# A change to a kernel

A Trainium2 kernel in raw Bass. Each change is traced through the code before it is run; then its result is given, and at the end why.

## The inputs

From the reference program:

~~~python
D_MODEL = 1024
BATCH = 1
SEQ = 1024
DEPTH = 1
CHUNK = 64
Q_BLOCK = 128
RET_HEADS = 4
RET_DK = 128
RET_DV = 256
RET_QK = RET_HEADS * RET_DK
RET_V = RET_HEADS * RET_DV
FOX_HEADS = 8
FOX_DH = 128
FOX_W = FOX_HEADS * FOX_DH
D_FF = (((8 * D_MODEL + 2) // 3 + 255) // 256) * 256
ROPE_THETA = 10000.0
EPS = 1e-6
SPLIT = (RET_QK, RET_QK, RET_V, RET_V, FOX_W, FOX_W, FOX_W, FOX_HEADS, D_MODEL, D_MODEL)
D_IN = 2 * RET_QK + 2 * RET_V + 3 * FOX_W + FOX_HEADS + 2 * D_MODEL
kernel_name = "hybrid_retention_fox_gated_block"
_drawn_inputs = setup_inputs
def setup_inputs(seed: int = 0) -> dict:
    key = jax.random.key(seed)
    ks = jax.random.split(key, 16)
    f32 = jnp.float32
    L, D = DEPTH, D_MODEL
    nrm = lambda k, shape, fan: jax.random.normal(k, shape, f32) * (fan ** -0.5)
    return {
        "x": jax.random.normal(ks[0], (BATCH, SEQ, D), f32),
        "c": jax.random.normal(ks[1], (BATCH, D), f32),
        "ada_w": nrm(ks[2], (L, D, 6 * D), D) * 0.5,
        "ada_b": 0.01 * jax.random.normal(ks[3], (L, 6 * D), f32),
        "norm1_w": 1.0 + 0.01 * jax.random.normal(ks[4], (L, D), f32),
        "w_in": nrm(ks[5], (L, D, D_IN), D),
        "b_f": 1.0 + 3.0 * jax.random.uniform(ks[6], (L, FOX_HEADS), f32),
        "ret_proj": nrm(ks[7], (L, RET_V, D), RET_V),
        "fox_proj": nrm(ks[8], (L, FOX_W, D), FOX_W),
        "w_out": nrm(ks[9], (L, D, D), D),
        "norm2_w": 1.0 + 0.01 * jax.random.normal(ks[10], (L, D), f32),
        "w_gate": nrm(ks[11], (L, D, D_FF), D),
        "w_up": nrm(ks[12], (L, D, D_FF), D),
        "w_down": nrm(ks[13], (L, D_FF, D), D_FF),
        "norm_f_w": 1.0 + 0.01 * jax.random.normal(ks[14], (D,), f32),
    }
def setup_inputs(seed=0):
    import zlib
    import numpy as np
    out = dict(_drawn_inputs(seed))
    spreads = {}
    factors = {'ada_b': 5.68, 'norm1_w': 8.0, 'norm2_w': 8.0, 'norm_f_w': 5.761}
    for name, (base, spread) in spreads.items():
        noise = np.random.default_rng([zlib.crc32(name.encode()), seed]).standard_normal(out[name].shape)
        drawn = base * np.exp(spread * noise) if base else spread * noise
        out[name] = __import__('jax').numpy.asarray(drawn.astype(out[name].dtype))
    for name, factor in factors.items():
        out[name] = (out[name] * factor).astype(out[name].dtype)
    return out
~~~

## The kernel

This version passes the check below. Parts that the changes do not touch are left out, as marked.

~~~python
import concourse.bass as bass
from concourse import mybir
from contextlib import ExitStack
import numpy as np
F32 = mybir.dt.float32
F32R = mybir.dt.float32r
ALU = mybir.AluOpType
ACT = mybir.ActivationFunctionType
P = 128
D = 1024
S = 1024
KT = D // P
TT = S // P
HALF = 512
RH, DK, DV, CHUNK = 4, 128, 256, 64
FH, DH = 8, 128
# ... lines 17 to 34 left out
RC = P + 4
def host_constants():
# ... lines 37 to 41 left out
    ident = np.eye(P)
# ... lines 43 to 54 left out
    mats = np.concatenate([ident, causal], 1)
    return {k: np.ascontiguousarray(v, dtype=np.float32)
            for k, v in {"mats": mats, "rope": rope.reshape(P, 2 * S), "ret": ret}.items()}
def hybrid_block(nc, x, c, ada_w, ada_b, norm1_w, w_in, b_f, ret_proj, fox_proj, w_out, norm2_w,
# ... lines 59 to 76 left out
    with ctx:
# ... lines 78 to 83 left out
        ps = ctx.enter_context(nc.psum_tensor("ps", [P, 8, HALF], F32))
        ident_f = sb("ident_f", [P, P])
        ident = ident_f[:, :]
        identR = sb("identR", [P, P], F32R)
# ... lines 88 to 177 left out
        kst = sb("kst", [P, 2, 2, S], F32R, st)
        vt_ro = sb("vt_ro", [P, 2048], F32, st)
        rv2 = sb("rv2", [P, 2, TT, DV], F32R, st)
        kd2 = sb("kd2", [P, 2, TT, DK], F32R, st)
        rm = sb("rm", [P, 2, HALF], F32, st)
# ... lines 183 to 187 left out
        rc = sb("rc", [P, RC], F32, st)
# ... lines 189 to 250 left out
        r_job, r_sw, r_m, r_chain, r_rot, r_hi, r_qk = (
            sem(f"r_{k}") for k in ("job", "sw", "m", "chain", "rot", "hi", "qk"))
        r_v, r_g, r_sc, r_st, r_sthi, r_stlo = (sem(f"r_{k}") for k in ("v", "g", "sc", "st", "sthi", "stlo"))
        r_tr, r_trhi, r_trlo = (sem(f"r_{k}") for k in ("tr", "trhi", "trlo"))
# ... lines 255 to 257 left out
        r_rtr, r_ym, r_yhi, r_ylo, r_pj, r_acc = (sem(f"r_{k}") for k in ("rtr", "ym", "yhi", "ylo", "pj", "acc"))
# ... lines 259 to 283 left out
        u_sum, u_hi, u_rdy, u_used, h_tr, h_mdd, h_mda = r_sw, r_m, r_chain, r_rot, r_hi, r_qk, r_v
        AFTER_QK = 4 * RH
        h_sum, h_hi, h_lo, x_sum = r_sc, r_st, r_sthi, r_stlo
        AFTER_ST = 2 * RH
        x_hi, x_lo = r_tr, r_trhi
# ... lines 289 to 299 left out
        def may_follow(turn):
            return not isinstance(turn, int) or turn > 0
# ... lines 302 to 314 left out
        def turn_order(first):
            return (0, 2, 1, 3) if first else range(4)
# ... lines 317 to 400 left out
        def _(sp):
            sp.dma_start(cvec[:, :], c).then_inc(s_cvec, 16)
            sp.dma_start(ident, k_mats[:, 0:P]).then_inc(s_const, 16)
# ... lines 404 to 426 left out
            def load(src, base, j, it=0, per=0, cols=True):
                n = base + j
                slot, turn = slot_turn(base, j - 2, it, per)
                if not isinstance(turn, int) or n >= 2:
# ... lines 431 to 468 left out
            def wd_load(m):
                src = wdown[ds(m * 2 * P, 2 * P), :].rearrange("(e p) d -> p e d", p=P)
                if not isinstance(m, int) or m > 0:
# ... lines 472 to 715 left out
            for t in POOL_ROWS:
                pool.wait_ge(n_r, TT + t + 1)
                pool.tensor_scalar(macc[:, t, :], resid[:, t, :], stat[:, 3, t:t + 1], None, ALU.mult).then_inc(n_xp, 1)
            pool.wait_ge(h_lo, H_ALL - 1)
            gate_up_units(1, (1,))
            for p in range(2, FT):
                gate_up_units(p)
        @block.tensor
        def _(pe):
            def mm(o, l, r, start, stop):
                return pe.matmul(o, l, r, start=start, stop=stop)
            def product(o, l, r, start, stop):
                mm(o, l[0], r[0], start, False)
                mm(o, l[0], r[1], False, False)
                return mm(o, l[1], r[0], False, stop)
            def pair(buf, cols):
                return buf[:, 0, cols], buf[:, 1, cols]
            def blk(t):
                return slice(t * P, (t + 1) * P)
            def job_part(bank, place, half, m0, m1):
                for m in range(m0, m1):
                    k, which = m // 3, m % 3
                    w = w_split[:, place[0], int(which == 2), blk(k)]
                    a = hT[:, int(which == 1), k, half * HALF:(half + 1) * HALF]
                    last = mm(ps[:, bank, :], w, a, m == 0, m == 23)
                return last
            def job_end(last, half, place, s):
                last.then_inc(s if half == 0 else w_used[place[0]], 1)
            def job(bank, place, half, s):
                if half == 0:
                    pe.wait_ge(w_ready[place[0]], place[1] + 1)
                job_end(job_part(bank, place, half, 0, 24), half, place, s)
            def norm_transposes(n, units):
                for u in units:
                    half, k = norm_unit(u)
                    if k == 0:
                        pe.wait_ge(n_xn, TT * n + 4 * half + 4)
                    if u >= 4:
                        pe.wait_ge(n_tmp[u % 2], 8 * n + u // 2 - 1)
                    for b in range(4):
                        last = pe.transpose(ps[:, 4 + u % 4, blk(b)], macc[:, 4 * half + b, blk(k)], ident)
                    last.then_inc(n_tr, 1)
            def first_jobs(places):
                for place in places:
                    pe.wait_ge(w_ready[place[0]], place[1] + 1)
                for half in range(2):
                    for k in range(KT):
                        if half == 0:
                            norm_transposes(0, [KT + k])
                        if k % 2 == 0:
                            pe.wait_ge(n_lo, 4 * half + k // 2 + 1)
                        last = [job_part(2 * j + half, places[j], half, 3 * k, 3 * k + 3) for j in range(2)]
                    for j in range(2):
                        job_end(last[j], half, places[j], r_job)
            pe.wait_ge(s_const, 80)
            pe.wait_ge(s_identr, 3)
            def vectors(n):
                pe.wait_ge(s_aused, (n + 1) * KT)
                for b in range(KT):
                    at = ada_cols(n * KT).start + b * P
                    last = mm(ps[:, n, b:b + 1], ada_acc[:, at:at + P], ones[:, :], True, True)
                last.then_inc(s_mod, 1)
            vectors(0)
            norm_transposes(0, range(4))
            vectors(1)
            norm_transposes(0, range(4, KT))
            def later_vectors():
                pe.wait_ge(s_aused, AUSED + 2 * KT)
                pe.wait_ge(r_state, 7)
                pe.wait_ge(r_ro, 8)
                pe.wait_ge(r_g, 4)
                for b in range(KT, 3 * KT):
                    mm(ps[:, 0, b:b + 1], ada_acc2[:, b // 16, blk(b % 16)], ones[:, :], True, True)
                for r, at in enumerate((0, D)):
                    for q in range(2):
                        last = mm(ps[0:1, 4 + 2 * r + q, :], ones[:, :],
                                  ada_acc2[:, r, at + q * HALF:at + (q + 1) * HALF], True, True)
                last.then_inc(s_mod, 1)
# ... lines 794 to 799 stand in the diff
                def ret_job(j, half):
                    u = 2 * j + half
                    if u < 2:
                        pe.wait_ge(r_g, h * 4)
                    elif u < 6:
                        pe.wait_ge(r_m, h * 4 + (2 * u - 7 if first else u - 1))
                    elif u < 10:
                        pe.wait_ge(r_v, h * 4 + u - 5)
                    else:
                        pe.wait_ge(r_g, h * 4 + u - 9)
                    job(u % 2, place[j], half, r_job)
# ... lines 811 to 816 stand in the diff
                for j in (1, 2):
# ... lines 818 to 823 stand in the diff
                    for b in range(4):
                        t = 4 * q + b
                        last = product(ps[:, 2 + q, blk(b)], pair(kst[:, 0], blk(t)), pair(rq2, blk(t)), True, True)
# ... lines 827 to 846 stand in the diff
                def added(b):
                    if b == 0:
                        pe.wait_ge(r_trlo, h * 6 + 6)
                        pe.wait_ge(r_acc, h * 16)
                    if b >= 2:
                        pe.wait_ge(r_state, h * 7 + b - 1)
                    product(ps[:, 4 + b % 2, 0:DV], pair(kd2[:, :, b], slice(0, DK)),
                            pair(rv2[:, :, b], slice(0, DV)), True, True).then_inc(r_inc, 1)
                def output(b):
                    if b == 0:
                        pe.wait_ge(r_stlo, h * 2 + 2)
                    if b >= 2:
                        pe.wait_ge(r_ro, h * 8 + b - 1)
                    o = ps[:, 6 + b % 2, 0:DV]
                    last = product(o, pair(kst[:, 1], blk(b)), pair(rv2[:, :, b], slice(0, DV)), True, b == 0)
                    if b > 0:
                        pe.wait_ge(r_stalo, h * 7 + b)
                        last = product(o, pair(rq2, blk(b)), pair(state2[:, (b - 1) % 3], slice(0, DV)), False, True)
                    last.then_inc(r_out, 1)
                job_part(0, place[4], 0, 10, 15)
                added(0)
                added(1)
                job_end(job_part(0, place[4], 0, 15, 24), 0, place[4], r_job)
                output(0)
                output(1)
                added(2)
                added(3)
                ret_job(4, 1)
                output(2)
                output(3)
                added(4)
                added(5)
                pe.wait_ge(w_ready[place[5][0]], place[5][1] + 1)
                pe.wait_ge(r_g, h * 4 + 1)
                job_part(0, place[5], 0, 0, 16)
                output(4)
                output(5)
                added(6)
                job_end(job_part(0, place[5], 0, 16, 24), 0, place[5], r_job)
                output(6)
                output(7)
                pe.wait_ge(r_g, h * 4 + 2)
                job_part(1, place[5], 1, 0, 18)
                for u in range(4):
                    q, e = u // 2, u % 2
                    if e == 0:
                        pe.wait_ge(r_ron, h * 2 + q + 1)
                    if u >= 2:
                        pe.wait_ge(r_ym, h * 4 + u - 1)
                    for b in range(4):
                        last = pe.transpose(ps[:, 2 + e, blk(b)], ro[:, 4 * q + b, blk(e)], ident)
                    last.then_inc(r_rtr, 1)
                    if u == 1:
                        job_end(job_part(1, place[5], 1, 18, 24), 1, place[5], None)
                if first:
                    later_vectors()
                pe.wait_ge(w_ready[following[0]], following[1] + 1)
                pe.wait_ge(r_g, h * 4 + 3)
                if first:
                    pe.wait_ge(s_modT, 3)
                job_part(0, following, 0, 0, BEGUN)
                for slot, turn in place[6:]:
                    pe.wait_ge(w_ready[slot], turn + 1)
                for u in range(16):
                    q, k = u // KT, u % KT
                    if k == 0:
                        pe.wait_ge(r_ylo, h * 4 + 2 * q + 2)
                    if first and u == 0:
                        pe.wait_ge(s_row, 4)
                    if u >= 4:
                        pe.wait_ge(r_acc, h * 16 + u - 3)
                    for e in range(2):
                        slot = place[6 + e][0]
                        last = product(ps[:, 4 + u % 4, :], pair(w_split[:, slot], blk(k)),
                                       pair(kst[:, e], slice(q * HALF, (q + 1) * HALF)), e == 0, e == 1)
                        if u == 15:
                            last.then_inc(w_used[slot], 1)
                    if u < 15:
# ... lines 925 to 940 left out
            pe.wait_ge(r_acc, 16 * RH)
            steps = [(0, s) for s in range(4)] + [(1, s) for s in range(8)]
            def fox_head(base, h, more):
# ... lines 944 to 947 left out
                def v_transposes(q):
                    pe.wait_ge(a_v, h * 2 + q + 1)
                    for b in range(4):
                        last = pe.transpose(ps[:, 6 + q, blk(b)], fvT[:, blk(4 * q + b)], ident)
# ... lines 952 to 979 left out
                for t in range(TT):
# ... lines 981 to 993 left out
                    for seg in range(0, n, HALF):
                        w = min(HALF, n - seg)
                        last = product(ps[:, 2 + seg // HALF, 0:w], pair(fq2, blk(t)),
                                       pair(fk2, slice(seg, seg + w)), True, True)
                    last.then_inc(a_s, 1)
                def p_transposes(n):
# ... lines 1000 to 1004 left out
                    for t in range(max(4 * g, s), 4 * g + 4):
                        at = (t * (t + 1) // 2 + s) * P
                        last = pe.transpose(ps[:, 4 + n % 2, blk(t - 4 * g)], probs[:, at:at + P], ident)
# ... lines 1008 to 1025 left out
                for u in range(16):
# ... lines 1027 to 1031 left out
                    last = product(ps[:, 2 + u % 4, :], pair(w_split[:, slot], blk(k)),
# ... lines 1033 to 1039 left out
            def pair_stage(base, pairs, s, bread):
                def first(e, which, i, place):
                    for half in range(2):
                        n = 4 * i + 2 * e + half
                        if not (isinstance(i, int) and i == 0 and e == 0):
                            pe.wait_ge(s["ga"] if which == 0 else bread, n - 1)
                        job(2 * which + half, place, half, s["job"])
                def second(i, places):
                    def part(u, e):
                        t, q = u // 2, u % 2
                        slot = places[e][0]
                        last = product(ps[:, 4 + u % 4, :], pair(f2_of(i, e), blk(t)),
# ... lines 1052 to 1058 left out
                    for u in range(4):
                        pe.wait_ge(s["acc"], 16 * i + u - 2 if isinstance(i, int) and i > 0 else 16 * i + 1)
# ... lines 1061 to 1071 left out
                for j in range(4):
                    if j > 0:
                        first(j // 2, j % 2, 0, slot_turn(base, j))
                def later(p, base, j0, it=0, per=0):
                    place = [slot_turn(base, j0 + j, it, per) for j in range(PAIR_TILES)]
                    if p == pairs - 1:
                        for j in range(4):
                            first(j // 2, j % 2, p, place[j])
                        second(p - 1, place[4:6])
                        return
                    first(0, 0, p, place[0])
                    second(p - 1, place[1:3])
                    first(0, 1, p, place[3])
                    first(1, 0, p, place[4])
                    first(1, 1, p, place[5])
# ... lines 1087 to 1095 left out
            def gate_up_part(bank, n, u, k, begin=True):
                w = wu[:, n % RING]
                return passes(ps[:, bank, :], (w[:, 0, blk(k)], w[:, 1, blk(k)]),
                              (act_q[u][:, 0, k, :], act_q[u][:, 1, k, :]), k, KT // 2 - 1, begin)
            def row_transposes(th, d):
# ... lines 1101 to 1116 left out
                for b in range(4):
                    last = pe.transpose(ps[:, bank, blk(b)], macc[:, 4 * th + b, blk(d)], ident)
# ... lines 1119 to 1153 left out
            for c, (m0, n_m) in enumerate(CHUNKS):
                for l in range(Q7):
# ... lines 1156 to 1160 left out
                    for b in range(4):
# ... lines 1162 to 1176 left out
                        for m in range(n_m):
                            if m0 + m == LAST:
                                unit = (kept_hi(l)[:, blk(b)], kept_lo(l)[:, blk(b)])
                            else:
                                unit = (da[g % 3][:, m, 0, blk(b)], da[g % 3][:, m, 1, blk(b)])
# ... lines 1182 to 1185 left out
        def _(act):
            def half_of(buf, half):
                return buf[:, half * HALF:(half + 1) * HALF]
            def unit_wait(s, count, half, place):
                if half == 0:
                    act.wait_ge(s, count)
                else:
                    act.wait_ge(w_used[place[0]], place[1] + 1)
            def norm_rows(n, rows, xn, ready=None, scale=True, skip=()):
                for t in range(TT + 2):
                    if t < TT:
                        if ready:
                            ready(t)
                        act.activation(xn[:, t, :], rows[:, t, :], ACT.Square,
                                       accum_out=stat[:, 0, t:t + 1]).then_inc(n_sq, 1)
                    if 0 <= t - 1 < TT:
                        act.wait_ge(n_ms, n * TT + t)
                        act.activation(stat[:, 2, t - 1:t], stat[:, 1, t - 1:t], ACT.Sqrt).then_inc(n_rt, 1)
                    if t >= 2 and scale and t - 2 not in skip:
                        act.wait_ge(n_r, n * TT + t - 1)
                        act.activation(xn[:, t - 2, :], rows[:, t - 2, :], ACT.Copy,
                                       scale=stat[:, 3, t - 2:t - 1]).then_inc(n_xn, 1)
            def norm_hi():
                act.wait_ge(s_amul, 1)
                act.wait_ge(s_modT, 2)
                for u in range(1, 16, 2):
                    k = norm_unit(u)[1]
                    act.wait_ge(n_tr, u + 1)
                    act.activation(turned(u), ps[:, 4 + u % 4, :].rearrange("p (b c) -> p b c", c=P), ACT.Identity,
                                   scale=amul[:, k:k + 1], bias=modT[:, k:k + 1]).then_inc(n_tmp[1], 1)
                    act.wait_ge(n_tmp[0], u // 2 + 1)
                    act.wait_ge(n_tmp[1], u // 2 + 1)
                    act.activation(split_pair(0, u // 2), turned_pair(u // 2), ACT.Copy).then_inc(n_hi, 1)
            for i in range(4):
                act.dma_start(resid0[:, 2 * i:2 * i + 2, :], x_v[:, 2 * i:2 * i + 2, :]).then_inc(s_x[i], 16)
            act.wait_ge(s_cvec, 16)
            act.activation(cact[:, :], cvec[:, :], ACT.Silu).then_inc(s_cact, 1)
            act.wait_ge(s_identr, 2)
            def x_rows(t):
                if t % 2 == 0:
                    act.wait_ge(s_x[t // 2], 16)
            norm_rows(0, resid0, macc, x_rows)
            act.dma_start(rope[:, :, :], k_rope.rearrange("p (a s) -> p a s", a=2)).then_inc(r_const, 16)
            act.dma_start(rc[:, :], k_ret[0]).then_inc(r_const, 16)
            norm_hi()
            def ret_head(h, first):
                place = [slot_turn(T_RET, j, h, RET_TILES) for j in range(RET_TILES)]
                def ret_wait(j, half):
                    unit_wait(r_job, h * 6 + j + 1, half, place[j])
                def v_copy(j):
                    for half in range(2):
                        ret_wait(j, half)
                        act.activation(half_of(vT[:, j - 2], half), ps[:, half, :], ACT.Copy).then_inc(r_v, 1)
                def gate(e, half):
                    ret_wait(4 + e, half)
                    act.activation(half_of(gT[:, e], half), ps[:, half, :], ACT.Silu).then_inc(r_g, 1)
                def state_hi(b):
                    act.wait_ge(r_state, h * 7 + b + 1)
                    if b >= 3:
                        act.wait_ge(r_out, h * 8 + b - 1)
                    act.activation(state2[:, b % 3, 0, :], state, ACT.Copy).then_inc(r_stahi, 1)
                def out_copy(b):
                    act.wait_ge(r_out, h * 8 + b + 1)
                    act.activation(ro[:, b, :], ps[:, 6 + b % 2, 0:DV], ACT.Copy).then_inc(r_ro, 1)
                    act.wait_ge(r_ro, h * 8 + b + 1)
                    act.activation(junk, ro[:, b, :], ACT.Square,
                                   accum_out=rss[:, 0, b:b + 1]).then_inc(r_ss, 1)
                act.wait_ge(r_const, 32 + h * 16)
                for i, u in enumerate(turn_order(first)):
                    j, half = u // 2, u % 2
                    ret_wait(j, half)
                    act.wait_ge(r_rot, h * 4 + i)
                    bank = 2 + half if first and u >= 2 else half
                    act.activation(rsw[0:P // 2, :], ps[P // 2:P, bank, :], ACT.Copy)
                    act.activation(rsw[P // 2:P, :], ps[0:P // 2, bank, :], ACT.Copy).then_inc(r_sw, 1)
                    act.wait_ge(r_rot, h * 4 + i + 1)
                    dst = rq2[:, 0, :] if j == 0 else kst[:, 0, 0, :]
# ... lines 1263 to 1276 stand in the diff
                    act.activation(rv2[:, 0, 4 * q:4 * q + 4, e * P:(e + 1) * P],
                                   ps[:, 2 + q, :].rearrange("p (b d) -> p b d", d=P), ACT.Copy).then_inc(r_trhi, 1)
                state_hi(0)
                state_hi(1)
                gate(0, 0)
                out_copy(0)
                out_copy(1)
                state_hi(2)
                state_hi(3)
                gate(0, 1)
                out_copy(2)
                out_copy(3)
                state_hi(4)
                state_hi(5)
                out_copy(4)
                out_copy(5)
                state_hi(6)
                gate(1, 0)
                out_copy(6)
                out_copy(7)
                act.wait_ge(r_ms, h + 1)
                act.activation(rss[:, 2, :], rss[:, 1, :], ACT.Sqrt).then_inc(r_rt, 1)
                for u in range(4):
                    q, e = u // 2, u % 2
                    if u == 2:
                        gate(1, 1)
                    act.wait_ge(r_ym, h * 4 + u + 1)
                    act.activation(half_of(kst[:, e, 0], q), rm[:, u % 2, :], ACT.Copy).then_inc(r_yhi, 1)
                if first:
                    act.wait_ge(s_row, 4)
                    act.dma_start(g_rows.rearrange("(o a) b -> o (a b)", o=1), grows).then_inc(s_rowout, 16)
                act.dma_start(rc[:, :], k_ret[ds(h + 1, 1)].rearrange("o p c -> p (o c)")).then_inc(r_const, 16)
            act.wait_ge(n_lo, 8)
            ret_head(0, True)
            with act.Fori(0, RH - 1) as i:
                ret_head(i + 1, False)
            act.wait_ge(r_const, 32 + 16 * RH)
            act.wait_ge(r_acc, 16 * RH)
            act.dma_start(ret_merge, macc[:, :, :].rearrange("p k s -> p (k s)")).then_inc(r_spill, 16)
            place = [slot_turn(T_FF, j) for j in range(3)]
            for half in range(2):
                unit_wait(g_job, 1, half, place[0])
                act.activation(half_of(fz[:, 0], half), ps[0:FH, half, :], ACT.Identity,
                               bias=bf[:, 0:1]).then_inc(g_z, 1)
            act.wait_ge(g_z, 2)
            act.activation(fz[:, 1, :], fz[:, 0, :], ACT.Abs).then_inc(g_abs, 1)
            act.wait_ge(g_abs, 1)
            act.activation(fz[:, 2, :], fz[:, 1, :], ACT.Exp, scale=-1.0).then_inc(g_exp, 1)
            act.wait_ge(g_exp, 1)
            act.activation(fz[:, 1, :], fz[:, 2, :], ACT.Ln, bias=1.0).then_inc(g_ln, 1)
            def qk_hi(n, base_count, job_count, p_of):
                j, half = n // 2, n % 2
                unit_wait(a_job, job_count + j, half, p_of[j])
                act.activation(half_of((fq2, fk2)[j][:, 0], half), ps[:, half, :], ACT.Copy,
                               scale=DH ** -0.5 if j == 0 else 1.0).then_inc(a_qkhi, 1)
            for n in range(4):
                qk_hi(n, 0, 1, place[1:])
            act.wait_ge(g_scan, SCANNED)
            act.dma_start(negf_rows, fcum).then_inc(g_store, 16)
            act.wait_ge(g_store, 16)
            act.dma_start(negf[:, :], negf_rows[0:1, :].partition_broadcast(P)).then_inc(a_nf, 16)
            def fox_head(base, h, more):
                per = FOX_TILES
                p_v = slot_turn(base, 0, h, per)
                p_next = [slot_turn(base, 1 + j, h, per) for j in range(2)]
                def v_copy(half):
                    unit_wait(a_job, h * 3 + 3, half, p_v)
                    act.activation(half_of(fvT, half), ps[:, half, :], ACT.Copy).then_inc(a_v, 1)
                def v_hi(q):
                    act.wait_ge(a_tr, h * 2 + q + 1)
                    act.activation(fv2[:, 0, 4 * q:4 * q + 4, :],
                                   ps[:, 6 + q, :].rearrange("p (b d) -> p b d", d=P), ACT.Copy).then_inc(a_vhi, 1)
                for t in range(TT):
                    if t >= 6:
                        v_hi(t - 6)
                    act.wait_ge(a_neg, h * 8 + t + 1)
                    at = t * (t + 1) // 2 * P
# ... lines 1354 to 1360 left out
                def y_hi(g):
                    act.wait_ge(a_pv, h * 12 + (4, 12)[g])
                    act.activation(half_of(fy2[:, 0], g), ps[:, 6 + g, :], ACT.Copy).then_inc(a_yhi, 1)
                for n, (g, s) in enumerate([(0, s) for s in range(4)] + [(1, s) for s in range(8)]):
# ... lines 1365 to 1368 left out
                    act.activation(pT2[:, n % 3, 0, c0:], ps[:, 4 + n % 2, c0:], ACT.Copy).then_inc(a_pthi, 1)
# ... lines 1370 to 1397 left out
            def hi_part(i, e, half, s):
                act.wait_ge(s["f"], 4 * i + 2 * e + half + 1)
                act.activation(half_of(f2_of(i, e)[:, 0], half), fin[:, half, :], ACT.Copy).then_inc(s["hi"], 1)
            def weight_hi(n):
# ... lines 1402 to 1422 left out
                act.activation(wu[:, n % RING, 0, :], src, ACT.Copy).then_inc(u_hi, 1)
            def pair_act(base, pairs, s, body, before):
                first = [slot_turn(base, j) for j in range(4)]
                body(base, 0, 0, first[0:2], s)
                body(base, 0, 1, first[2:4], s)
# ... lines 1428 to 1454 left out
            def mod_block(d):
                act.wait_ge(h_tr, AFTER_QK + KT + d + 1)
                act.activation(macc[:, 4:8, d * P:(d + 1) * P], ps[:, 4 + d % 4, :].rearrange("p (b c) -> p b c", c=P),
                               ACT.Identity, scale=amul[:, d:d + 1],
                               bias=modT[:, 3 * KT + d:3 * KT + d + 1]).then_inc(h_mda, 1)
            def unit_hi(u):
                for kp in range(2):
# ... lines 1462 to 1467 left out
                    act.activation(unit_part(u, 0, kp), by_k(unit_source(u, kp)), ACT.Copy).then_inc(h_hi, 1)
# ... lines 1469 to 1482 left out
            def f_hi(m, l):
# ... lines 1484 to 1491 left out
                if m == LAST:
# ... lines 1493 to 1498 left out
                    act.activation(kept_hi(l), src, ACT.Copy).then_inc(x_hi, 1)
# ... lines 1500 to 1503 left out
                act.activation(fu[:, e % 3, 0, :], src, ACT.Copy).then_inc(x_hi, 1)
            def down_hi(g):
# ... lines 1506 to 1514 left out
                act.activation(db[g % 3][:, 0, 0:n_m], dr[g % 4][:, 0:n_m], ACT.Copy).then_inc(d_hi, 1)
            act.wait_ge(h_lo, H_ALL)
            act.wait_ge(u_used, AFTER_QK + PLACE[1] + 1)
            act.activation(snap[:, 0, :], ps[:, 0, :], ACT.Copy).then_inc(c_snap, 1)
            act.activation(snap[:, 1, :], ps[:, 1, :], ACT.Copy).then_inc(c_snap, 1)
# ... lines 1520 to 1523 left out
            for p in range(1, FT):
# ... lines 1525 to 1527 left out
                def snapshot(i, bank, u):
                    act.wait_ge(u_used, AFTER_QK + Q7 * p + u + 1)
                    act.activation(snap[:, i, :], ps[:, bank, :], ACT.Copy).then_inc(c_snap, 1)
# ... lines 1531 to 1578 left out
            for c in range(len(CHUNKS)):
                for l in range(Q7):
                    g = Q7 * c + l
                    if l == 0:
# ... lines 1583 to 1587 left out
                        for b in range(4):
                            act.wait_ge(d_pj, AFTER_OUT + 4 * g + b + 1)
                            act.activation(dn1[:, b, :], ps[:, bank_of(c, l, b), :], ACT.Copy).then_inc(d_copy, 1)
# ... lines 1591 to 1600 left out
            def square(dst, src, at):
                return act.activation(dst, src, ACT.Square, scale=D ** -0.5, accum_out=at)
# ... lines 1603 to 1620 left out
        def _(dve):
# ... lines 1622 to 1637 left out
                dve.reciprocal(stat[:, 3, t:t + 1], stat[:, 2, t:t + 1]).then_inc(n_r, 1)
            def norm_steps(n, t, final=None):
                if 0 <= t - 1 < TT:
                    mean(n, t - 1)
                if 0 <= t - 2 < TT:
                    inverse(n, t - 2)
                if final and 0 <= t - 3 < TT:
                    final(t - 3)
            def modulate():
                def lo_pair(i):
                    dve.wait_ge(n_hi, i + 1)
                    lo(split_pair(1, i), turned_pair(i), split_pair(0, i)).then_inc(n_lo, 1)
                dve.wait_ge(s_amul, 1)
                dve.wait_ge(s_modT, 2)
                for u in range(0, 16, 2):
                    k = norm_unit(u)[1]
                    dve.wait_ge(n_tr, u + 1)
                    dve.tensor_scalar(turned(u), ps[:, 4 + u % 4, :].rearrange("p (b c) -> p b c", c=P), amul[:, k:k + 1],
                                      modT[:, k:k + 1], ALU.mult, ALU.add).then_inc(n_tmp[0], 1)
                    if u >= 2:
                        lo_pair(u // 2 - 1)
                lo_pair(7)
            dve.wait_ge(s_const, 80)
            dve.memset(rss2[:, :], 0.0)
            dve.tensor_copy(identR[:, :], ident).then_inc(s_identr, 1)
            dve.tensor_copy(causal_s[:, :], causal_f).then_inc(s_identr, 1)
            dve.memset(ones[:, :], 1.0).then_inc(s_identr, 1)
            dve.wait_ge(s_cact, 1)
            dve.wait_ge(s_abias, 16)
            for n in range(AUSED):
                dve.wait_ge(s_aload[n % 8], 16 * (n // 8) + 16)
                if n > 0:
                    dve.wait_ge(s_aused, n)
                acc = ada_acc[:, ada_cols(n)]
                dve.scalar_tensor_tensor(out=acc, in0=ada_piece(n), scalar=cact[:, n % KT:n % KT + 1],
                                         in1=acc, op0=ALU.mult, op1=ALU.add).then_inc(s_aused, 1)
                if n % 2 == 1:
                    norm_steps(0, n // 2 + 1)
                if n == 12:
                    dve.wait_ge(s_mod, 1)
                    dve.tensor_copy(modT[:, KT:2 * KT], ps[:, 0, 0:KT]).then_inc(s_modT, 1)
                    dve.wait_ge(s_modT, 1)
                    dve.scalar_tensor_tensor(out=amul[:, :], in0=modT[:, KT:2 * KT], scalar=1.0, in1=nw[:, 0, :],
                                             op0=ALU.add, op1=ALU.mult).then_inc(s_amul, 1)
            norm_steps(0, TT + 1)
            dve.wait_ge(s_mod, 2)
            dve.tensor_copy(modT[:, 0:KT], ps[:, 1, 0:KT]).then_inc(s_modT, 1)
            modulate()
            def ada_sums(first, units):
                for n in units if first else ():
                    ch, k = n // KT, n % KT
                    if k == 0:
                        dve.wait_ge(s_abias, 16 * ch + 32)
                    early = len(ada_early)
                    if n < early:
                        dve.wait_ge(s_early[n], 16)
                        src = ada_early[n]
                    else:
                        dve.wait_ge(s_aload2[n % 2], 16 * ((n - early) // 2) + 16)
                        src = ada_ring2[:, n % 2, :]
                    dve.wait_ge(s_aused, AUSED + n)
                    dve.scalar_tensor_tensor(out=ada_acc2[:, ch, :], in0=src,
                                             scalar=cact[:, k:k + 1], in1=ada_acc2[:, ch, :],
                                             op0=ALU.mult, op1=ALU.add).then_inc(s_aused, 1)
            def ret_head(h, first):
                place = [slot_turn(T_RET, j, h, RET_TILES) for j in range(RET_TILES)]
                dve.wait_ge(r_const, 32 + h * 16)
                order = list(turn_order(first))
                def qk_lo(i):
                    j, half = order[i] // 2, order[i] % 2
                    buf = rq2 if j == 0 else kst[:, 0]
                    dve.wait_ge(r_hi, h * 4 + i + 1)
                    lo(half_of(buf[:, 1], half), rm[:, i % 2, :], half_of(buf[:, 0], half)).then_inc(r_qk, 1)
                for i, u in enumerate(order):
                    half = u % 2
                    dve.wait_ge(r_sw, h * 4 + i + 1)
                    if i < 2:
                        dve.wait_ge(r_ylo, h * 4)
# ... lines 1716 to 1721 stand in the diff
                    dve.wait_ge(r_chain, h * 4 + i + 1)
                    tt(rm[:, i % 2, :], rm[:, i % 2, :], rsw[:, :], ALU.add).then_inc(r_rot, 1)
                    if i > 0:
                        qk_lo(i - 1)
                    if i == 1:
                        ada_sums(first, [0])
                qk_lo(3)
                ada_sums(first, [1, 2])
                def st_lo(q):
                    dve.wait_ge(r_sthi, h * 2 + q + 1)
                    lo(half_of(kst[:, 1, 1], q), rm[:, q, :], half_of(kst[:, 1, 0], q)).then_inc(r_stlo, 1)
                dve.wait_ge(r_qk, h * 4 + 4)
                for q in range(2):
                    dve.wait_ge(r_sc, h * 2 + q + 1)
                    tt(rm[:, q, :].rearrange("p (b t) -> p b t", t=P),
                       ps[:, 2 + q, :].rearrange("p (b t) -> p b t", t=P),
                       rc[:, 0:P].unsqueeze(1).to_broadcast([P, 4, P]), ALU.mult).then_inc(r_st, 1)
                st_lo(0)
                st_lo(1)
                ada_sums(first, [3, 4, 5, 6])
# ... lines 1742 to 1748 stand in the diff
                    e, q = n // 2, n % 2
                    at = (slice(None), slice(4 * q, 4 * q + 4), slice(e * P, (e + 1) * P))
                    dve.wait_ge(r_trhi, h * 6 + n + 3)
                    lo(rv2[:, 1][at], ps[:, 2 + q, :].rearrange("p (b d) -> p b d", d=P),
                       rv2[:, 0][at]).then_inc(r_trlo, 1)
                def state_step(b):
                    dve.wait_ge(r_inc, h * 7 + b + 1)
                    dve.wait_ge(r_stalo, h * 7 + b)
                    if b == 0:
                        dve.tensor_copy(state, ps[:, 4, 0:DV]).then_inc(r_state, 1)
                    else:
                        dve.scalar_tensor_tensor(out=state, in0=state, scalar=rc[:, P + 3:P + 4],
                                                 in1=ps[:, 4 + b % 2, 0:DV], op0=ALU.mult,
                                                 op1=ALU.add).then_inc(r_state, 1)
                    dve.wait_ge(r_stahi, h * 7 + b + 1)
                    lo(state2[:, b % 3, 1, :], state, state2[:, b % 3, 0, :]).then_inc(r_stalo, 1)
                for b in range(7):
                    state_step(b)
                    ada_sums(first, {1: [7], 3: [8, 9], 5: [10, 11], 6: [12, 13]}.get(b, ()))
                dve.wait_ge(r_ss, h * 8 + 8)
                dve.tensor_scalar(rss[:, 1, :], rss[:, 0, :], rc[:, P + 2:P + 3], EPS,
                                  ALU.mult, ALU.add).then_inc(r_ms, 1)
                dve.wait_ge(r_rt, h + 1)
                dve.reciprocal(rss[:, 3, :], rss[:, 2, :]).then_inc(r_rg, 1)
                dve.wait_ge(r_rg, h * 2 + 1)
                dve.tensor_scalar(rss[:, 3, :], rss[:, 3, :], rc[:, P + 1:P + 2], None, ALU.mult).then_inc(r_rg, 1)
                dve.wait_ge(r_rg, h * 2 + 2)
                for q in range(2):
                    o = ro[:, 4 * q:4 * q + 4, :]
                    tt(o, o, rss[:, 3, 4 * q:4 * q + 4].unsqueeze(2).to_broadcast([P, 4, DV]),
                       ALU.mult).then_inc(r_ron, 1)
                ada_sums(first, [14, 15])
                def y_lo(u):
                    q, e = u // 2, u % 2
                    dve.wait_ge(r_yhi, h * 4 + u + 1)
                    lo(half_of(kst[:, e, 1], q), rm[:, u % 2, :], half_of(kst[:, e, 0], q)).then_inc(r_ylo, 1)
                for u in range(4):
                    q, e = u // 2, u % 2
                    dve.wait_ge(r_g, h * 4 + (3, 4)[q])
                    dve.wait_ge(r_rtr, h * 4 + u + 1)
                    if u < 2:
                        dve.wait_ge(r_stlo, h * 2 + 2)
                    else:
                        dve.wait_ge(r_ylo, h * 4 + u - 1)
                    tt(rm[:, u % 2, :], ps[:, 2 + e, :], half_of(gT[:, e], q), ALU.mult).then_inc(r_ym, 1)
                    if u > 0:
                        y_lo(u - 1)
                y_lo(3)
                if first:
                    dve.wait_ge(s_mod, 3)
                    dve.tensor_copy(modT[:, 3 * KT:5 * KT], ps[:, 0, KT:3 * KT]).then_inc(s_modT, 1)
                    for n in range(4):
                        dve.tensor_copy(grows[:, n * HALF:(n + 1) * HALF], ps[0:1, 4 + n, :]).then_inc(s_row, 1)
                dve.wait_ge(r_acc, h * 16)
                for u in range(16):
                    q, k = u // KT, u % KT
                    if u < 15:
                        dve.wait_ge(r_pj, h * 15 + u + 1)
                    else:
                        dve.wait_ge(w_used[place[7][0]], place[7][1] + 1)
                    o = half_of(macc[:, k], q)
                    if first:
                        if u == 4:
                            dve.wait_ge(s_rowout, 16)
                        dve.tensor_copy(o, ps[:, 4 + u % 4, :]).then_inc(r_acc, 1)
                    else:
                        tt(o, ps[:, 4 + u % 4, :], o, ALU.add).then_inc(r_acc, 1)
            ret_head(0, True)
            with dve.Fori(0, RH - 1) as i:
                ret_head(i + 1, False)
            dve.wait_ge(g_abs, 1)
            dve.tensor_scalar(fz[:, 0, :], fz[:, 0, :], 0.0, None, ALU.min).then_inc(g_scan, 1)
            dve.memset(runs[0][:, :, 0:16], 0.0).then_inc(g_scan, 1)
            def scan_start():
                dve.wait_ge(g_ln, 1)
                dve.wait_ge(g_scan, 2)
                tt(runs[0][:, :, 16:48], fz[:, 1, :].rearrange("p (n w) -> p n w", w=32),
                   fz[:, 0, :].rearrange("p (n w) -> p n w", w=32), ALU.subtract).then_inc(g_scan, 1)
# ... lines 1827 to 1927 left out
            def merge(i, e, s):
# ... lines 1929 to 1934 left out
                for half in range(2):
# ... lines 1936 to 1941 left out
                    if not (isinstance(i, int) and i == 0 and e == 0):
# ... lines 1943 to 1949 left out
            def swiglu(i, e, s, place):
                for half in range(2):
# ... lines 1952 to 1957 left out
                    if not (isinstance(i, int) and i == 0 and e == 0):
# ... lines 1959 to 1977 left out
            def pair_dve(base, pairs, s, body, after):
                col = 1 if base == T_WO else 2
                dve.memset(begun[:, col:col + 1], 0.0).then_inc(s["acc"], 1)
                first = [slot_turn(base, j) for j in range(4)]
                body(0, 0, s, first[1])
                body(0, 1, s, first[3])
# ... lines 1984 to 2235 left out
~~~

## The check

Each version is built for the chip and then run in the instruction-level simulator with its race detector on. The run must end, and the outputs must be finite and agree with the reference within bounds. A version can fail by a data race, a semaphore race, a deadlock, NaN or inf, wrong values, a read of memory that it has not written, or a refusal by the build. The simulator fills memory that was never written with NaN and refuses most reads of bytes that still belong to an earlier tile.

## Change 1, to the kernel above

~~~diff
--- before.py
+++ after.py
@@ -794,6 +794,11 @@
             BEGUN = 16
             def rest_begun(place, s):
                 job_end(job_part(0, place, 0, BEGUN, 24), 0, place, s)
+            def k_turned(h, q, first):
+                pe.wait_ge(r_rot, h * 4 + (2 if first and q == 0 else q + 3))
+                for b in range(4):
+                    last = pe.transpose(ps[:, 4 + q, blk(b)], rm[:, 1 if first else q, blk(b)], ident)
+                last.then_inc(r_tr, 1)
             def ret_head(h, first):
                 place = [slot_turn(T_RET, j, h, RET_TILES) for j in range(RET_TILES)]
                 following = slot_turn(T_RET, RET_TILES, h, RET_TILES)
@@ -811,6 +816,7 @@
                 if first:
                     pe.wait_ge(s_modT, 2)
                     first_jobs(place[0:2])
+                    k_turned(0, 0, True)
                 else:
                     rest_begun(place[0], r_job)
                     ret_job(0, 1)
@@ -818,6 +824,9 @@
                     if not (first and j == 1):
                         ret_job(j, 0)
                         ret_job(j, 1)
+                pe.wait_ge(r_acc, h * 16)
+                for q in range(1 if first else 0, 2):
+                    k_turned(h, q, first)
                 pe.wait_ge(r_qk, h * 4 + 4)
                 pe.wait_ge(r_ym, h * 4)
                 for q in range(2):
@@ -827,20 +836,17 @@
                     last.then_inc(r_sc, 1)
                 ret_job(3, 0)
                 ret_job(3, 1)
-                for q in range(2):
-                    pe.wait_ge(r_st, h * 2 + q + 1)
-                    for b in range(4):
-                        t = 4 * q + b
-                        mm(ps[:, 2 + q, blk(b)], kst[:, 0, 0, blk(t)], identR[:, :], True, False)
-                        last = mm(ps[:, 2 + q, blk(b)], kst[:, 0, 1, blk(t)], identR[:, :], False, True)
-                    last.then_inc(r_tr, 1)
-                pe.wait_ge(r_v, h * 4 + 4)
+                pe.wait_ge(r_v, h * 4 + 3)
                 for n in range(4):
                     e, q = n // 2, n % 2
                     if n == 0:
                         pe.wait_ge(w_ready[place[4][0]], place[4][1] + 1)
                     job_part(0, place[4], 0, (0, 4, 6, 8)[n], (4, 6, 8, 10)[n])
-                    pe.wait_ge(r_trlo, h * 6 + n + 1)
+                    pe.wait_ge(r_v, h * 4 + 2 * e + 2)
+                    if n < 2:
+                        pe.wait_ge(r_st, h * 2 + n + 1)
+                    else:
+                        pe.wait_ge(r_trlo, h * 6 + n + 1)
                     for b in range(4):
                         last = pe.transpose(ps[:, 2 + q, blk(b)], vT[:, e, blk(4 * q + b)], ident)
                     last.then_inc(r_tr, 1)
@@ -1263,14 +1269,14 @@
                     act.activation(half_of(dst, half), rm[:, i % 2, :], ACT.Copy).then_inc(r_hi, 1)
                 v_copy(2)
                 for q in range(2):
+                    act.wait_ge(r_tr, h * 6 + q + 1)
+                    act.activation(kd2[:, 0, 4 * q:4 * q + 4, :],
+                                   ps[:, 4 + q, :].rearrange("p (b d) -> p b d", d=P), ACT.Copy,
+                                   scale=rc[:, P:P + 1]).then_inc(r_trhi, 1)
+                for q in range(2):
                     act.wait_ge(r_st, h * 2 + q + 1)
                     act.activation(half_of(kst[:, 1, 0], q), rm[:, q, :], ACT.Copy).then_inc(r_sthi, 1)
                 v_copy(3)
-                for q in range(2):
-                    act.wait_ge(r_tr, h * 6 + q + 1)
-                    act.activation(kd2[:, 0, 4 * q:4 * q + 4, :],
-                                   ps[:, 2 + q, :].rearrange("p (b d) -> p b d", d=P), ACT.Copy,
-                                   scale=rc[:, P:P + 1]).then_inc(r_trhi, 1)
                 for n in range(4):
                     e, q = n // 2, n % 2
                     act.wait_ge(r_tr, h * 6 + n + 3)
@@ -1716,6 +1722,8 @@
                     else:
                         dve.wait_ge(r_qk, h * 4 + i - 1)
                     bank = 2 + half if first and u >= 2 else half
+                    if first and i == 3:
+                        dve.wait_ge(r_tr, 1)
                     tt(rm[:, i % 2, :], ps[:, bank, :], half_of(rope[:, 0], half), ALU.mult).then_inc(r_m, 1)
                     tt(rsw[:, :], rsw[:, :], half_of(rope[:, 1], half), ALU.mult).then_inc(r_chain, 1)
                     dve.wait_ge(r_m, h * 4 + i + 1)
@@ -1742,7 +1750,7 @@
                 for q in range(2):
                     dve.wait_ge(r_trhi, h * 6 + q + 1)
                     dve.scalar_tensor_tensor(out=kd2[:, 1, 4 * q:4 * q + 4, :].rearrange("p b d -> p (b d)"),
-                                             in0=ps[:, 2 + q, :], scalar=rc[:, P:P + 1],
+                                             in0=ps[:, 4 + q, :], scalar=rc[:, P:P + 1],
                                              in1=f(kd2[:, 0, 4 * q:4 * q + 4, :]).rearrange("p b d -> p (b d)"),
                                              op0=ALU.mult, op1=ALU.subtract).then_inc(r_trlo, 1)
                 for n in range(4):
~~~

### Trace

1. Hunks in order.
 - PE helper `k_turned`: waits `r_rot`, transposes four 128-column blocks of `rm` into bank 4+q, increments `r_tr`.
 - PE, first head: `k_turned(0, 0, True)` after `first_jobs`.
 - PE: wait `r_acc >= 16h`, then the remaining `k_turned` calls, before the score products.
 - PE: the `identR` products from `kst` into banks 2+q go, with their `r_st` waits. `r_v` drops from 4h+4 to 4h+3. Each V unit gets an `r_v` wait and either an `r_st` or an `r_trlo` wait.
 - ACT: the high part of `kd2` reads bank 4+q and moves before the `kst[:, 1, 0]` copies and `v_copy(3)`.
 - DVE: at i=3 of the first head, wait `r_tr >= 1` before writing `rm`.
 - DVE: the low part of `kd2` reads bank 4+q.

2. Which `rm` slot holds K? In head 0 the order is (0, 2, 1, 3). i=0 is Q half 0 in slot 0, i=1 is K half 0 in slot 1, i=2 is Q half 1 in slot 0, and i=3 is K half 1 in slot 1. The helper reads slot 1 for both. For q=0 it waits `r_rot >= 2`, the increment of the i=1 final add; for q=1 it waits `r_rot >= 4`. In a later head, i=2 is K half 0 in slot 0 and i=3 is K half 1 in slot 1. The helper reads slot q after 4h+3 and 4h+4. For h=2 that is 11 and 12, and DVE posts one increment per i. The slots and counts agree.

3. Can DVE overwrite K half 0 in slot 1 before PE has read it? In head 0 the next write is `tt(rm[:, i % 2, :], ps...)` at i=3, preceded by `dve.wait_ge(r_tr, 1)`. The first `r_tr` increment rides on the last block of q=0. The i=2 write goes to slot 0. In later heads i=3 writes slot 1 while PE may read slot 0, so they are disjoint.

4. The next overwrite of `rm` is the mask product, slot q, after `r_sc >= 2h+q+1`. PE issues both turns before any score product. The Trainium skill's TensorE page says matmuls start and complete in program order, so `r_sc` 2h+1 implies that both K turns have read their operands. ACT's high copies and DVE's low parts are covered by `dve.wait_ge(r_qk, h * 4 + 4)`.

5. Does bank 4 hold anything live in head 0? Norm units 12 and 13 were the last in banks 4 and 5. `first_jobs` waits `n_lo` up to 4+3+1 = 8. `lo_pair(7)` follows `n_hi` 8, which follows both `n_tmp` semaphores at 8, so every norm reader is finished. In head h>0, banks 4 to 7 held the previous projection, whose last readers post `r_acc`. The new `pe.wait_ge(r_acc, h * 16)` precedes both turns; for h=1 it is 16, which covers u=15 in bank 7 and everything before it.

6. Who writes banks 4 and 5 next? `added(0)` waits `r_trlo >= 6h+6`. Low K parts are increments 1 and 2, and V parts are 3 to 6, so both K banks have been drained. ACT and DVE share bank 4: DVE waits `r_trhi >= 6h+1` for q=0, after ACT's read of bank 4 completes. ACT's read of bank 5 is complete by then too: DVE's `st_lo(1)` has waited `r_sthi` 2h+2, which ACT posts after both `kd2` reads. No same-bank pair is open.

7. Deadlock in head 0? PE stands at `r_rot >= 2`. ACT for i=0 needs `r_job` 1 and for i=1 `r_job` 2, both posted in `first_jobs`. DVE for i=0 and i=1 needs `r_sw` and `r_ylo >= 0`. So 2 is reached without `r_tr`. DVE at i=3 waits for `r_tr` 1, which PE then posts. PE's following `ret_job(2, 0)` needs `r_m` 1 and `ret_job(2, 1)` needs `r_m` 3, both before DVE's new wait has any bearing. The turn of q=1 needs `r_rot` 4, which ACT and DVE reach before `v_copy(2)`.

8. Deadlock after the ACT reordering? After `v_copy(2)` ACT waits `r_tr` 6h+1 and 6h+2; PE posts them needing only `r_rot` and `r_acc`. The `kst` copies then wait `r_st`, which DVE posts after `r_sc` and without any `r_trhi`. `v_copy(3)` needs jobs 3: PE issues those after `r_v` 4h+1 and 4h+2, both from `v_copy(2)`. PE's `r_v >= 4h+3` then follows. DVE's `st_lo` needs `r_sthi`, which no later DVE work feeds. The chain moves forward only.

9. Is bank 0 free for `job_part(0, place[4], ...)` with only 4h+3? V's second tile has half 0 in bank 0, and its copy is `r_v` 4h+3. Half 1 is in bank 1, next written by `ret_job(4, 1)`, u=9, which waits `r_v` 4h+4.

10. V units:
 - n=0: `r_v` 4h+2 makes `vT[:, 0]` whole; `r_st` 2h+1 frees bank 2 of its scores.
 - n=1: `r_st` 2h+2 frees bank 3.
 - n=2: `r_v` 4h+4 makes `vT[:, 1]` whole; `r_trlo` 6h+3 is V unit 0's low part, which last read bank 2.
 - n=3: `r_trlo` 6h+4 frees bank 3 in the same way.
 
 ACT's read of each bank precedes `r_trhi`, on which the low part waits. The removed K products had also held banks 2 and 3, and `r_st` replaces exactly that hold.

11. Does moving the `kd2` write earlier hit the previous head's readers? The last of those are the `added` products on PE, all issued before this head's K turn. ACT waits on that turn's `r_tr`, and PE completes matmuls in order. `rc` is awaited at the head's start by `r_const` on both engines. `kst[:, 0]` loses a reader only; its y overwrite still comes after the score products.

12. Are the values right? Previously PE summed high and low parts of K through the identity. Now `rm` itself, whose high and low parts those were, is transposed into [t, d], scaled by the same `rc[:, P:P+1]`. The low part subtracts the high part just stored. `rm` and `ident` are F32 and `ps` is F32, 4*128 columns filling one bank. No accumulation group is open in banks 4 or 5, so clearing written bits there harms nothing. DVE's `scalar_tensor_tensor` has one PSUM tensor input, which is allowed.

13. Counters: `r_tr` still rises 6 per head (2 K, 4 V), so `x_hi`, which reuses it, starts from the same total. The new waits on `r_rot` and `r_tr` each meet a single incrementing engine. The lines that lay out `rm` (183 to 187) and `r_ret` helpers are partly left out, but no changed line alters an allocation.

14. Weighing: the riskiest new access is PE's read of `rm[:, 1]` in head 0, a slot that DVE reuses two rotations later. `dve.wait_ge(r_tr, 1)` at i=3 closes it, and `r_sc` closes the later mask write. Bank 4 and 5 reuse is closed by `n_lo`, `r_acc` and `r_trlo`. No fault was found, so the version should pass.

Verdict before the run: it passes the check (chance of passing: 92 in 100).

### Result

The version passed the check. It also gave the right result on a Trainium2 chip.

## Why change 1 passed

A near version failed with a data race:

~~~text
PsumBankConflict: PSUM bank conflict (core 0): PE WRITE(ps) and the earlier Activation READ(ps) both use PSUM bank 0, partitions 0-31, and nothing orders them: the earlier instruction is Activation instruction #66 and engine PE is only synchronized with Activation instructions through #61.
Prior Instruction I-9111 : ACT Activation wait:S[r_job]>=4 out=[dt.float32@b_vt_ro_set+1024:[[2048, 128], [1, 512]]] in=[dt.float32@ps_set:[[4096, 128], [1, 512]], 0, 1, 0] func=ActivationFunctionType.Copy  update:S[r_v]++1
[cut]
~~~

From that version to this one:

~~~diff
--- before.py
+++ after.py
@@ -795,8 +795,8 @@
             def rest_begun(place, s):
                 job_end(job_part(0, place, 0, BEGUN, 24), 0, place, s)
-            def k_turned(h, q):
-                pe.wait_ge(r_rot, h * 4 + (2 if isinstance(h, int) and q == 0 else q + 3))
+            def k_turned(h, q, first):
+                pe.wait_ge(r_rot, h * 4 + (2 if first and q == 0 else q + 3))
                 for b in range(4):
-                    last = pe.transpose(ps[:, 4 + q, blk(b)], rm[:, 1 if isinstance(h, int) else q, blk(b)], ident)
+                    last = pe.transpose(ps[:, 4 + q, blk(b)], rm[:, 1 if first else q, blk(b)], ident)
                 last.then_inc(r_tr, 1)
             def ret_head(h, first):
@@ -817,5 +817,5 @@
                     pe.wait_ge(s_modT, 2)
                     first_jobs(place[0:2])
-                    k_turned(0, 0)
+                    k_turned(0, 0, True)
                 else:
                     rest_begun(place[0], r_job)
@@ -827,5 +827,5 @@
                 pe.wait_ge(r_acc, h * 16)
                 for q in range(1 if first else 0, 2):
-                    k_turned(h, q)
+                    k_turned(h, q, first)
                 pe.wait_ge(r_qk, h * 4 + 4)
                 pe.wait_ge(r_ym, h * 4)
@@ -837,4 +837,5 @@
                 ret_job(3, 0)
                 ret_job(3, 1)
+                pe.wait_ge(r_v, h * 4 + 3)
                 for n in range(4):
                     e, q = n // 2, n % 2
~~~

The most easily broken place is PSUM bank 0 where the gate job starts. The removed K products no longer delay PE there, and ACT now does the `kd2` work, besides the `kst[:, 1, 0]` copies that already stood there, before `v_copy(3)`, so that bank's copy comes late. `pe.wait_ge(r_v, h * 4 + 3)` holds PE until `v_copy(3)` has read half 0, before `job_part(0, place[4], 0, (0, 4, 6, 8)[n], (4, 6, 8, 10)[n])` writes bank 0.

The near version lacks this line. PE's last `r_v` wait before that job is the one in `ret_job(3, 1)`, 4h+2, and the in-loop wait stands after the first `job_part`. The message shows exactly that: Activation #66 waits `r_job` >= 4 and writes `b_vt_ro_set+1024`, which is half 0 of `vT[:, 1]`. PE is ordered only through #61. Counting back over two `kd2` and two `kst` copies, #61 is the second copy of `v_copy(2)`, increment 4h+2.

Deciding rule, from the PSUM page and the message: two engines on one bank and quadrant must be ordered. The earlier kernel waited for 4h+4 there. For banks 4 and 5, the K turns wait for the earlier readers through `n_lo` in the first head and `pe.wait_ge(r_acc, h * 16)` in later heads, and `r_trlo` 6h+6 holds the next writes there, those of `added`.

The trace in hindsight. The forecast was right. Step 9 decided it: 4h+3 frees bank 0, and bank 1 waits for 4h+4 at u=9; both recount correctly. Step 13 is false in "The lines that lay out `rm` (183 to 187)": its declaration is printed, `rm = sb("rm", [P, 2, HALF], F32, st)`, and the left-out lines follow it. That step also names "`r_ret` helpers", and no `r_ret` is printed. Neither carried the verdict. Step 14 ranked the `rm` slot as riskiest, while the near version broke on bank 0. The pass settles, for the simulator, the doubts on deadlock and on bank 4 and 5 reuse; the chip run gave the right result.

To carry over. When PE work is removed or moved and the other engine's copies are reordered, check for each PSUM bank that the wait before PE's next write still covers that bank's last read, by its exact increment and placed before the first write.
